# A change to a kernel

A Trainium2 kernel in raw Bass. Each change is traced through the code before it is run; then its result is given, and at the end why.

## The inputs

From the reference program:

~~~python
D_MODEL = 2048
BATCH = 1
SEQ = 256
DEPTH = 1
D_CONV = D_MODEL // 2
CONV_GROUPS = 16
CONV_WIDTH = 3
D_ATTN = D_MODEL - D_CONV
N_HEADS = 8
HEAD_DIM = D_ATTN // N_HEADS
D_MIX = D_CONV + D_ATTN
D_IN = 4 * D_CONV + 4 * D_ATTN
MOBA_BLOCK = 256
MOBA_TOPK = 3
Q_CHUNK = 64
EPS = 1e-6
CTX_LEN = 256
GRID_W = 64
HEAD_DIM_2 = 64
N_Q_HEADS = D_MODEL // (2 * HEAD_DIM_2)
N_KV_HEADS = N_Q_HEADS // 4
ATTN_WIDTH = N_Q_HEADS * HEAD_DIM_2
KV_WIDTH = N_KV_HEADS * HEAD_DIM_2
POOL_WINDOWS = (2, 4, 8, 16)
POOL_GROUPS = len(POOL_WINDOWS)
POOL_WIDTH = D_MODEL - ATTN_WIDTH
POOL_GROUP_DIM = POOL_WIDTH // POOL_GROUPS
MIX_WIDTH = ATTN_WIDTH + POOL_WIDTH
IN_WIDTH = ATTN_WIDTH + 2 * KV_WIDTH + POOL_WIDTH
D_FF = 4 * D_MODEL
WINDOW = 128
BLOCK = 128
ROPE_BASE = 10000.0
N_MOD = 6
NEG_INF = -1e30
_drawn_inputs = setup_inputs
def setup_inputs(seed=0):
    out = dict(first_inputs(seed))
    for name, value in second_inputs(seed + 1).items():
        if name != "x":
            out[name + "_2"] = value
    return out
def setup_inputs(seed=0):
    import zlib
    import numpy as np
    out = dict(_drawn_inputs(seed))
    spreads = {}
    factors = {'ctx_2': 4.045,
     'norm_attn_w_2': 8.0,
     'norm_mlp_w_2': 7.36,
     'attn_sink_2': 8.0,
     'pool_scale_2': 3.065,
     'final_norm_w_2': 2.915}
    for name, (base, spread) in spreads.items():
        noise = np.random.default_rng([zlib.crc32(name.encode()), seed]).standard_normal(out[name].shape)
        drawn = base * np.exp(spread * noise) if base else spread * noise
        out[name] = __import__('jax').numpy.asarray(drawn.astype(out[name].dtype))
    for name, factor in factors.items():
        out[name] = (out[name] * factor).astype(out[name].dtype)
    return out
~~~

## The kernel

This version passes the check below. Parts that the changes do not touch are left out, as marked.

~~~python
from contextlib import ExitStack, contextmanager
import numpy as np
import concourse.bass as bass
from concourse import mybir
ALU = mybir.AluOpType
ACT = mybir.ActivationFunctionType
AX = mybir.AxisListType
F32 = mybir.dt.float32
F32R = mybir.dt.float32r
BF16 = mybir.dt.bfloat16
P = 128
T = 256
D = 2048
KT = D // P
# ... lines 15 to 18 left out
HEADS = 8
CONV_TILES = 8
UNITS_IN, UNITS_OUT = 64, 16
UNITS_KV, UNITS_Q, UNITS_U = 8, 8, 8
MLP_GROUPS = 4
U_OUT1 = UNITS_IN
U_KV = U_OUT1 + UNITS_OUT
U_Q = U_KV + UNITS_KV
U_POOL = U_Q + UNITS_Q
U_OUT2 = U_POOL + UNITS_U
U_MLP = U_OUT2 + UNITS_OUT
UNITS = U_MLP + MLP_GROUPS * 2 * KT
RING = 4
WINDOWS = (2, 4, 8, 16)
PAD = 8
# ... lines 34 to 41 left out
ADA_TILES = 96
SH_A, SC_A, G_A, SH_M, SC_M, G_M = range(0, ADA_TILES, KT)
LAPS = {
# ... lines 45 to 47 left out
    "act q": {"p_turned": 4, "p_copied": 4, "hi_done": 4, "values": 2, "nt_hi": 2, "tile": 2, "es_ready": 2, "probs_ready": 8},
    "act w_out_2": {"sqs": 4, "sq_ready": 4, "hi_done": 8},
# ... lines 50 to 57 stand in the diff
    "dve up": {"seq": 2, "lo_done": 4, "nt": 2, "inB": 2},
    "dve down": {"lo_done": 4},
    "dve last down": {"seq": 2, "lo_done": 4, "sqs": 2, "sq_added": 2},
}
class Turns:
    def __init__(self):
        self.base, self.i, self.per, self.local = {}, None, {}, {}
    def value(self, name, back=0):
# ... lines 66 to 77 left out
    def lap(self, eng, n, name):
        self._close()
        per = LAPS.get(name, {})
        with eng.Fori(0, n) as i:
            self.i, self.per = i, per
            yield i
        assert self.local == per, (name, self.local)
        for name, count in per.items():
            self.base[name] = self.base.get(name, 0) + n * count
        self.i, self.per, self.local = None, {}, {}
def program(nc, t_in, out):
    with ExitStack() as ctx:
        def sb(name, shape, dt=F32):
            return ctx.enter_context(nc.sbuf_tensor(name, shape, dt))
        def sem(name):
            return ctx.enter_context(nc.semaphore(name))
        resid = sb("resid", [P, KT, T])
        actA = sb("actA", [P, KT, 2 * T], F32R)
        actB = sb("actB", [P, KT, 2 * T], F32R)
# ... lines 97 to 99 left out
        ada_raw = sb("ada_raw", [P, 2, 4, 512])
        vec = sb("vec", [P, NVEC])
        adav = sb("adav", [P, 2, ADA_TILES])
        scale_a = sb("scale_a", [P, 2, KT])
        scale_m = sb("scale_m", [P, KT])
        ident = sb("ident", [P, P])
        ones = sb("ones", [P, P])
# ... lines 107 to 112 stand in the diff
        ms = sb("ms", [P, 4])
        rr = sb("rr", [P, 4])
        neg_half = sb("neg_half", [P, 4])
        sqsum = sb("sqsum", [P, T])
        t4 = sb("t4", [P, 4, T])
# ... lines 118 to 123 stand in the diff
        qg, kn, ze = (W[:, i * T:(i + 1) * T] for i in range(4, 7))
        Vt1 = W[:, 1792:2048]
# ... lines 126 to 136 left out
        with nc.sbuf_tensor("x_tok", [P, 2, D], F32) as x_tok, nc.sbuf_tensor("ctx_tok", [P, 2, D], F32) as ctx_tok:
            pass
        with nc.sbuf_tensor("mix1", [P, 4, 8, T], F32) as mix1:
            pass
        y_attn, z_attn, y_conv, z_conv = (mix1[:, i] for i in range(4))
        with nc.sbuf_tensor("actC", [P, KT, 2 * T], F32R) as actC:
            pass
        with nc.sbuf_tensor("blk2", [P, 8192], F32) as blk2:
# ... lines 145 to 157 left out
        ADA = ctx.enter_context(nc.psum_tensor("ADA", [P, 512], F32))
        M = ctx.enter_context(nc.psum_tensor("M", [P, 512], F32))
        S = [ctx.enter_context(nc.psum_tensor(f"S{i}", [P, 512], F32)) for i in range(4)]
# ... lines 161 to 166 stand in the diff
        tok_in, ctxtok_in, resid_in, pool_in, blk2_in = (
            sem(n) for n in ("tok_in", "ctxtok_in", "resid_in", "pool_in", "blk2_in"))
        raw_full = [sem(f"raw_full{i}") for i in range(RING)]
        ada_full = [sem(f"ada_full{i}") for i in range(2)]
        ctx_full = [sem(f"ctx_full{i}") for i in range(4)]
        hi_done = sem("hi_done")
        lo_done = sem("lo_done")
        w_used = sem("w_used")
# ... lines 175 to 180 stand in the diff
        sum_ready = sem("sum_ready")
        sum_taken = sem("sum_taken")
        sq_added = sem("sq_added")
        x_new = sem("x_new")
        c_exp, es_ready = sem("c_exp"), sem("es_ready")
        ms_ready = sem("ms_ready")
        rstd_ready = sem("rstd_ready")
        diag_ready = sem("diag_ready")
        bc_ready = sem("bc_ready")
        nt_ready = sem("nt_ready")
        nt_hi = sem("nt_hi")
        inA, inB, inC = sem("inA"), sem("inB"), sem("inC")
        c_ready, scale_ready = sem("c_ready"), sem("scale_ready")
        const_ready = sem("const_ready")
        scores_ready, negmax_ready, probs_ready, probs_scaled = (sem(n) for n in (
# ... lines 196 to 199 left out
        qk_ready, z_exp, z_used = sem("qk_ready"), sem("z_exp"), sem("z_used")
# ... lines 201 to 206 left out
        block = ctx.enter_context(nc.Block())
        @block.sync
        def _(sp):
            stream, ada_w = t_in["stream"], t_in["w_ada"]
            def weight(slot, n, first=False):
                row = n if isinstance(n, int) else sp.snap(n)
                if not first:
                    free = n - 3 if isinstance(n, int) else sp.snap(n - 3)
# ... lines 215 to 227 stand in the diff
            sp.dma_start(maskb[:], t_in["masks"]).then_inc(small_in, 16)
            sp.dma_start(resid[:], t_in["xT"]).then_inc(resid_in, 16)
# ... lines 230 to 263 stand in the diff
            sp.wait_ge(out_sent, 64)
        def one(i, add=0):
            return slice(i + add, i + add + 1) if isinstance(i, int) else bass.ds(i + add if add else i, 1)
        class At:
            def __init__(self, base, per=0, i=0):
                self.base, self.per, self.i = base, per, i
            def unit(self, j, add=0, times=1):
                v = (self.base + j) * times + add
                return v if isinstance(self.i, int) and not self.i else self.i * (self.per * times) + v
            def loads(self, j, half):
                v = self.base // 2 + 2 + (2 * j + half) // 4
                return v if isinstance(self.i, int) and not self.i else self.i * (self.per // 2) + v
        @block.gpsimd
        def _(pool):
# ... lines 278 to 294 left out
            with pool.Fori(0, 3) as i:
                for s in range(4):
                    pool.wait_ge(inC, i * 4 + s + 1)
                    pool.dma_start(ctx_raw[:, s:s + 1], t_in["ctxT"][:, bass.ds(i * 4 + 4 + s, 1)]).then_inc(ctx_full[s], 16)
            power(13)
            pool.wait_ge(w_used, 2 * U_KV + 8)
            pool.dma_start(inv_count, t_in["inv_count"]).then_inc(blk2_in, 16)
# ... lines 302 to 308 stand in the diff
            power(15)
        @block.tensor
        def _(pe):
            turn = Turns()
            def half_unit(at, j, half, x, ready=None, ready_base=0):
                slot = (2 * j + half) % RING
                pe.wait_ge(lo_done, at.unit(j, 1 + half, 2))
                if half == 0 and not (isinstance(at.i, int) and at.base + j < 2):
                    pe.wait_ge(evac_done, at.unit(j, -1))
                bank = G[j % 2][:, 0:T]
                for n in range(KT // 2):
                    k = half * KT // 2 + n
                    if ready is not None:
                        pe.wait_ge(ready, ready_base + k + 1)
                    cols = slice(n * P, (n + 1) * P)
                    pe.matmul(bank, hi[:, slot, cols], x[:, k, 0:T], start=(k == 0), stop=False, skip_group_check=True)
                    pe.matmul(bank, lo[:, slot, cols], x[:, k, 0:T], start=False, stop=False, skip_group_check=True)
                    m = pe.matmul(bank, hi[:, slot, cols], x[:, k, T:2 * T], start=False, stop=(k == KT - 1),
                                  skip_group_check=True)
                m.then_inc(w_used, 1)
            def unit(at, j, x, ready=None, ready_base=0, ada=None):
                half_unit(at, j, 0, x, ready, ready_base)
                if ada is not None:
                    if ada % KT == 0 and ada > 0:
                        ada_turn()
                    else:
                        ada_rows(ada)
                half_unit(at, j, 1, x, ready, ready_base)
                if ada is not None and ada % KT == 0 and ada > 0:
                    ada_rows(ada)
            def ada_rows(n):
                block, k = divmod(n, KT)
                if n == 0:
# ... lines 342 to 350 stand in the diff
                pe.wait_ge(ada_copied, turn.next("block"))
                for m in range(4):
# ... lines 353 to 358 stand in the diff
                n = turn.next("sum", 1)
                if not (isinstance(n, int) and n == 0):
                    pe.wait_ge(sum_taken, n)
                for c, x in enumerate(tiles):
                    m = pe.matmul(SUMS[:, c:c + 1], x, ones[:, 0:1], start=(c == 0), stop=(c == len(tiles) - 1),
                                  skip_group_check=True)
# ... lines 365 to 368 left out
            def head_scores():
# ... lines 370 to 373 left out
                pe.matmul(S[0][:, T:3 * P], maskb[:, 0], maskb[:, 1], start=False, stop=True,
                          skip_group_check=True).then_inc(scores_ready, 1)
# ... lines 376 to 382 left out
            def head_values():
# ... lines 384 to 386 left out
                pe.matmul(S[3][:, P:T], Vt1[:, P:T], PT1[:, T:3 * P], start=False, stop=True,
                          skip_group_check=True).then_inc(head_ready, 1)
            ss0 = [sq[:, 0, 0:P], sq[:, 0, P:T]]
            ss1 = [sq[:, 1, 0:P], sq[:, 1, P:T]]
# ... lines 391 to 422 stand in the diff
                if tail:
                    broadcast()
# ... lines 425 to 429 left out
                    broadcast(CTX_BC)
            for h in range(CONV_TILES):
# ... lines 432 to 438 stand in the diff
                token_sums(ssum, wait_sq=False)
            def turn_values(y, evacuated, copied):
                pe.wait_ge(evac_done, evacuated)
                pe.wait_ge(v_copied, copied)
                pe.transpose(S[2][:, 0:P], y[:, 0:P], ident[:])
                pe.transpose(S[2][:, P:T], y[:, P:T], ident[:]).then_inc(v_turned, 1)
            def rotate(y, evacuated):
                pe.wait_ge(evac_done, evacuated)
                n = turn.next("rot", 1)
                if not (isinstance(n, int) and n == 0):
# ... lines 449 to 462 stand in the diff
            turn_values(y2[:, 1], U_KV + 4, 9)
            unit(at, 5, actA)
# ... lines 465 to 490 left out
            def tile_values(s):
# ... lines 492 to 495 left out
                pe.wait_ge(rope_done, turn.value("rot"))
                for k in range(4):
                    v = V2 if k < 2 else Vc
                    for h in range(2):
                        g = 128 * s + 64 * h
# ... lines 501 to 507 stand in the diff
                if last:
# ... lines 509 to 517 stand in the diff
                    tile_scores(1 - s)
            turn.base["scaled"] = HEADS
# ... lines 520 to 540 stand in the diff
                if g == 0:
                    pe.wait_ge(pool_in, 16)
                else:
                    pe.wait_ge(inB, KT + 8 + 2 * g)
# ... lines 545 to 568 left out
            for g in range(MLP_GROUPS):
                base = U_MLP + 2 * KT * g
                pair_units(8, base, actA, inA if g == 0 else None, 2 * KT)
# ... lines 572 to 577 stand in the diff
        def _(act):
            turn = Turns()
            def own(event):
                act.wait_ge(event, turn.next(event.name))
            def copy(dst, src):
                return act.activation(dst, src, ACT.Copy)
            def split(at, j, half=1):
                slot = (2 * j + half) % RING
                act.wait_ge(raw_full[slot], at.loads(j, half) * 16)
                act.wait_ge(w_used, at.unit(j, 1 + half, 2))
                copy(hi[:, slot], raw[:, slot]).then_inc(hi_done, 1)
                own(hi_done)
            def evacuated(at, j):
                act.wait_ge(evac_done, at.unit(j, 1))
# ... lines 592 to 597 left out
            def ada_copy(block):
                act.wait_ge(ada_used, (block + 1) * KT)
                copy(adas, ADA[:]).then_inc(ada_copied, 1)
                own(ada_copied)
# ... lines 602 to 710 left out
            act.wait_ge(ctxtok_in, 16)
            for t in range(2):
# ... lines 713 to 729 stand in the diff
            def square(at, j, src):
                n = turn.next("sqs")
# ... lines 732 to 735 left out
            def out_body(at, i, ctx_too):
                for j in range(4):
                    u = bass.ds(i * 4 + j, 1)
                    split(at, j, 0)
                    if ctx_too:
# ... lines 741 to 750 stand in the diff
                own(v_copied)
            at = At(U_KV)
# ... lines 753 to 804 left out
            with turn.lap(act, 3, "act q") as i:
                at = At(U_Q + 2, 2, i)
                slot(at, 0, y2[:, 0], True, True, bass.ds(i, 1), roped=i * 2 + 3)
                slot(at, 1, y2[:, 1], True, True, bass.ds(i + 4, 1), roped=i * 2 + 4)
# ... lines 809 to 815 stand in the diff
                for m in range(2):
                    high(actB[:, 8 + 2 * g + m, 0:T], t4[:, m])
# ... lines 818 to 852 left out
        def _(dve):
            turn = Turns()
            turn.base[sq_added.name] = 2
            def own(event):
                dve.wait_ge(event, turn.next(event.name))
            BC3 = BC.rearrange("p (a t) -> p a t", a=1)
            CTX_BC3 = CTX_BC.rearrange("p (a t) -> p a t", a=1)
            def seq(ins):
                ins.then_inc(dve_seq, 1)
                dve.wait_ge(dve_seq, turn.next("seq"))
            def tt(dst, a, b, op):
                return dve.tensor_tensor(dst, a, b, op)
            def split(at, j, half=1):
                slot = (2 * j + half) % RING
                dve.wait_ge(hi_done, at.unit(j, 5 + half, 2))
                tt(lo[:, slot], raw[:, slot], hi[:, slot], ALU.subtract).then_inc(lo_done, 1)
                own(lo_done)
# ... lines 870 to 873 left out
            def evacuated(at, j):
                dve.wait_ge(evac_done, at.unit(j, 1))
            def low(dst_hi, dst_lo, src, done):
                dve.wait_ge(nt_hi, turn.next("nt"))
                tt(dst_lo, src, dst_hi, ALU.subtract).then_inc(done, 1)
                own(done)
# ... lines 880 to 896 left out
            def norm_tiles(first, n, gain, shift, src=resid):
                for k in range(first, first + n):
                    ins = dve.scalar_tensor_tensor(t4[:, k % 4], src[:, k], gain(k), BC, ALU.mult, ALU.mult)
# ... lines 900 to 908 left out
            def col(name, k=0, n=1):
                a = VEC[name]
                return vec[:, a + k:a + k + n] if isinstance(k, int) else vec[:, bass.ds(k + a, n)]
            def silu(dst):
                dve.wait_ge(z_exp, turn.next("z"))
                seq(dve.tensor_scalar(ze, ze, 1.0, None, ALU.add))
# ... lines 915 to 922 stand in the diff
                    ins = tt(adav[:, r, tiles].rearrange("p (m g) -> p m g", m=4), both[:, r],
# ... lines 924 to 929 stand in the diff
                seq(dve.reduce_max(sm[:, 1:2], S[0][:, P:3 * P], AX.X))
                dve.scalar_tensor_tensor(sm[:, 2:4], sm[:, 0:2], -1.0, sm[:, 4:6], ALU.mult, ALU.mult).then_inc(negmax_ready, 1)
                own(negmax_ready)
            def head_scale():
                dve.wait_ge(probs_ready, turn.value("head"))
                seq(dve.reciprocal(sm[:, 8:10], sm[:, 6:8]))
# ... lines 936 to 952 stand in the diff
                dve.wait_ge(sum_taken, turn.value("sum"))
# ... lines 954 to 959 left out
                dve.wait_ge(bc_ready, turn.value("norm"))
                dve.scalar_tensor_tensor(kn, yk, col("k_gain"), BC, ALU.mult, ALU.mult).then_inc(qk_ready, 1)
                own(qk_ready)
                split(at, 3)
# ... lines 964 to 978 stand in the diff
                split(at, 0)
                if i is not None:
                    low(actB[:, one(i), 0:T], actB[:, one(i), T:2 * T], t4[:, 1:2], inB)
# ... lines 982 to 992 stand in the diff
                seq(dve.scalar_tensor_tensor(qg, upad[:, 1:1 + T], cw[:, 1:2], qg, ALU.mult, ALU.add))
                seq(dve.scalar_tensor_tensor(qg, upad[:, 2:2 + T], cw[:, 2:3], qg, ALU.mult, ALU.add))
                y = y_conv[:, one(j)]
                tt(y, qg.rearrange("p (a t) -> p a t", a=1), yv.rearrange("p (a t) -> p a t", a=1), ALU.mult).then_inc(x_new, 1)
# ... lines 997 to 1001 left out
                if tail:
                    take_sums(ss[:, 4:6], SUMS[:, 0:2])
                    dve.wait_ge(sum_taken, turn.value("sum"))
# ... lines 1005 to 1010 stand in the diff
            dve.wait_ge(small_in, 96)
# ... lines 1012 to 1022 left out
            for r in range(2):
                tt(cpad[:, :, 6 + r], col("c", KT * r, KT), sm[:, KT * r:KT * (r + 1)], ALU.mult).then_inc(c_ready, 1)
                own(c_ready)
            dve.wait_ge(resid_in, 16)
# ... lines 1027 to 1052 stand in the diff
            mean_square(ss[:, 6:8], CONV_TILES * P)
            diagonal(0)
            dve.wait_ge(bc_ready, turn.value("norm"))
            for b in range(4):
# ... lines 1057 to 1061 left out
                for k in (2 * b, 2 * b + 1):
                    low(actB[:, 8 + k, 0:T], actB[:, 8 + k, T:2 * T], t4[:, 1 + k % 2], inB)
            def add_squares(s):
# ... lines 1065 to 1076 stand in the diff
                    dve.tensor_scalar(t4[:, 3:4], t4[:, 2:3], adav[:, 1, u], None,
                                      ALU.add).then_inc(nt_ready, 1)
                    own(nt_ready)
# ... lines 1080 to 1086 stand in the diff
            dve.wait_ge(sum_taken, turn.value("sum"))
            mean_square(ss[:, 8:10], D)
            seq(dve.memset(sqsum[:], 0.0))
            at = At(U_KV)
            def scaled_rope(y, dst, done=None):
# ... lines 1092 to 1095 left out
                dve.wait_ge(rope_done, turn.value("rot"))
                ins = tt(dst, t2a, t2b, ALU.add)
                if done is not None:
                    ins.then_inc(done, 1)
# ... lines 1100 to 1107 stand in the diff
                    dve.wait_ge(bc_ready, turn.value("norm"))
                if n < 4:
# ... lines 1110 to 1131 left out
            def slot(at, s, before, last, sink=None, out_tile=None):
                split(at, s, 0)
                if before:
                    for t in range(2):
                        dve.wait_ge(p_turned, turn.next("p_turned") * 2 + HEADS)
                        dve.tensor_copy(turned[:, 1, :, t * P:(t + 1) * P],
                                        S[2 + t][:].rearrange("p (k t) -> p k t", k=4)).then_inc(p_copied2, 1)
                        own(p_copied2)
                if last:
                    scaled_rope(y2[:, 1 - s], qr, qr_ready)
                    seq(dve.tensor_copy(sm[:, 32:36], sinks[:, sink]))
                if before:
                    low(actB[:, out_tile, 0:T], actB[:, out_tile, T:2 * T], M[:, 0:T].rearrange("p (a t) -> p a t", a=1), inB)
                if last:
                    tile_softmax(1 - s)
                split(at, s)
                if last:
                    tile_scale()
# ... lines 1150 to 1153 left out
            with turn.lap(dve, 3, "dve q") as i:
                at = At(U_Q + 2, 2, i)
                slot(at, 0, True, True, bass.ds(i * 8 + 4, 4), bass.ds(i, 1))
                slot(at, 1, True, True, bass.ds(i * 8 + 8, 4), bass.ds(i + 4, 1))
            at = At(U_POOL)
# ... lines 1159 to 1165 stand in the diff
                if g:
                    dve.wait_ge(pool_ready, g)
                for m in range(2):
                    src, bufs, width, length = upad2[:, m], (wsA, wsB), 1, T + 2 * PAD
                    while width < w:
                        length -= width
                        dst = bufs[0]
                        seq(tt(dst[:, 0:length], src[:, 0:length], src[:, width:width + length], ALU.add))
                        src, bufs, width = dst, bufs[::-1], 2 * width
# ... lines 1175 to 1218 left out
            dve.wait_ge(scale_ready, 3)
            dve.wait_ge(bc_ready, turn.value("norm"))
            for b in range(4):
# ... lines 1222 to 1235 stand in the diff
                    if gate is None:
                        tt(acc[:, u], acc[:, u], summed(at, j), ALU.add).then_inc(evac_done, 1)
                    else:
                        seq(tt(t4[:, 2 + j:3 + j], acc[:, u], summed(at, j), ALU.add))
                        dve.scalar_tensor_tensor(resid[:, u], t4[:, 2 + j:3 + j], gate, resid[:, u], ALU.mult,
                                                 ALU.add).then_inc(evac_done, 1)
                    if splits:
                        split(at, j)
# ... lines 1244 to 1255 stand in the diff
                                 adav[:, 0, bass.ds(i * 2 + G_M + j, 1)])
                    for j in range(2):
# ... lines 1258 to 1316 left out
    up, down = a["w_mlp_up_2"][0], a["w_mlp_down_2"][0]
# ... lines 1318 to 1348 left out
~~~

## The check

Each version is built for the chip and then run in the instruction-level simulator with its race detector on. The run must end, and the outputs must be finite and agree with the reference within bounds. A version can fail by a data race, a semaphore race, a deadlock, NaN or inf, wrong values, a read of memory that it has not written, or a refusal by the build. The simulator fills memory that was never written with NaN and refuses most reads of bytes that still belong to an earlier tile.

## Change 1, to the kernel above

~~~diff
--- before.py
+++ after.py
@@ -50,8 +50,6 @@
     "act up": {"nt_hi": 2, "hi_done": 4},
     "act down": {"hi_done": 4},
     "act last down": {"hi_done": 4, "sqs": 2, "sq_ready": 2},
-    "dve heads": {"head": 1, "seq": 4, "negmax_ready": 1, "lo_done": 8, "probs_scaled": 1, "sum": 2, "sum_taken": 2, "ms_ready": 1, "norm": 1, "diag_ready": 1, "qk_ready": 1, "z": 1},
-    "dve conv": {"seq": 7, "nt_ready": 1, "lo_done": 8, "nt": 1, "inB": 1, "x_new": 1, "z": 1, "sum": 1, "sum_taken": 1},
     "dve w_out": {"seq": 4, "nt_ready": 4, "lo_done": 8, "nt": 4, "inC": 4, "sqs": 4, "sq_added": 4},
     "dve q": {"p_turned": 4, "p_copied2": 4, "rot": 2, "seq": 14, "rope_done": 2, "qr_ready": 2, "nt": 2, "inB": 2, "scores": 8, "negmax_ready": 2, "lo_done": 4, "tile": 2, "probs_scaled": 8},
     "dve w_out_2": {"lo_done": 8, "sqs": 4, "sq_added": 4},
@@ -107,6 +105,7 @@
         sel = sb("sel", [P, 2])
         sel8 = sb("sel8", [P, 8])
         cpad = sb("cpad", [P, KT, 38])
+        part = sb("part", [P, 512])
         maskb = sb("maskb", [P, 4, P], BF16)
         sinks = sb("sinks", [P, 32])
         ss = sb("ss", [P, 12])
@@ -118,6 +117,7 @@
         sq = sb("sq", [P, 2, T])
         sm = sb("sm", [P, 48])
         W = sb("W", [P, 4096])
+        part_m = W[:, 0:2048].rearrange("p (c n) -> p c n", c=4)
         diag, adas = W[:, 3328:3584], W[:, 3584:4096]
         ctx_raw = W[:, 0:1024].rearrange("p (s t) -> p s t", s=4)
         yq, yk, yv, yz = (W[:, i * T:(i + 1) * T] for i in range(4))
@@ -161,6 +161,8 @@
         BC = M[:, 0:T]
         SUMS = S[1][:, 3 * P:3 * P + 4]
         ROT = M[:, T:2 * T]
+        PART = S[1][:, 3 * P + 8:3 * P + 12]
+        PARTS = S[1][:, 0:KT]
         CTX_BC = S[3][:, T:2 * T]
         ORDER = (0, 2, 1, 3)
         small_in = sem("small_in")
@@ -175,6 +177,7 @@
         evac_done = sem("evac_done")
         ada_used = sem("ada_used")
         ada_copied = sem("ada_copied")
+        ada_taken, part_summed, part_added = sem("ada_taken"), sem("part_summed"), sem("part_added")
         ada_summed = sem("ada_summed")
         ada_added = sem("ada_added")
         sq_ready = sem("sq_ready")
@@ -215,13 +218,6 @@
                     sp.wait_ge(lo_done, free)
                 src = stream[row] if isinstance(row, int) else stream[bass.ds(row, 1)].rearrange("a p n -> (a p) n")
                 sp.dma_start(raw[:, slot, :], src).then_inc(raw_full[slot], 16)
-            def ada(n, slot, first=False):
-                row = n if isinstance(n, int) else sp.snap(n)
-                if not first:
-                    free = n - 1 if isinstance(n, int) else sp.snap(n - 1)
-                    sp.wait_ge(ada_used, free)
-                src = ada_w[row] if isinstance(row, int) else ada_w[bass.ds(row, 1)].rearrange("a p n -> (a p) n")
-                sp.dma_start(ada_raw[:, slot].rearrange("p k n -> p (k n)"), src).then_inc(ada_full[slot], 16)
             sp.dma_start(x_tok[:], t_in["x_tok"]).then_inc(tok_in, 16)
             for dst, name in ((vec, "vec"), (ident, "ident"), (ones, "ones"), (sel, "sel"), (sinks, "sinks")):
                 sp.dma_start(dst[:], t_in[name]).then_inc(small_in, 16)
@@ -230,34 +226,47 @@
             for s in range(RING):
                 weight(s, s, first=True)
             sp.dma_start(ctx_tok[:], t_in["ctx_tok"]).then_inc(ctxtok_in, 16)
+            def ada_load(row, slot, event=None, value=0):
+                if event is not None:
+                    sp.wait_ge(event, value if isinstance(value, int) else sp.snap(value))
+                src = ada_w[row] if isinstance(row, int) else ada_w[bass.ds(sp.snap(row), 1)].rearrange("a p n -> (a p) n")
+                sp.dma_start(ada_raw[:, slot].rearrange("p k n -> p (k n)"), src).then_inc(ada_full[slot], 16)
             for n in range(RING, 2 * RING):
                 weight(n % RING, n)
-            ada(0, 0, first=True)
-            ada(1, 1, first=True)
-            with sp.Fori(0, U_KV // 4) as i:
-                for j in range(4):
-                    ada(i * 4 + j + 2, j % 2)
-                    weight(2 * j % RING, i * 8 + 2 * j + 8)
-                    weight((2 * j + 1) % RING, i * 8 + 2 * j + 9)
+            ada_load(0, 0)
+            ada_load(2 * KT, 1)
+            for u in range(U_KV):
+                n = u // 2 + 1
+                if u < U_OUT1 - 2 and u % 2 == 0:
+                    ada_load(n, 0, ada_used, n)
+                elif u < U_OUT1 - 2:
+                    ada_load(2 * KT + n, 1, ada_taken, n)
+                elif u == U_OUT1 - 2:
+                    ada_load(4 * KT, 0, ada_used, 2 * KT)
+                elif u == U_OUT1 - 1:
+                    ada_load(4 * KT + 1, 1, ada_taken, 2 * KT)
+                elif u < U_KV - 2:
+                    e = u - U_OUT1 + 2
+                    ada_load(4 * KT + e, e % 2, ada_used, 2 * KT + e - 1)
+                weight(2 * u % RING, 2 * u + 8)
+                weight((2 * u + 1) % RING, 2 * u + 9)
             with sp.Fori(0, UNITS_KV * 2 // RING) as i:
                 for j in range(RING):
                     weight(j, i * RING + 2 * U_KV + 8 + j)
-            def q_lap(i, more):
-                ada(i * 4 + 82, 0)
-                ada(i * 4 + 83, 1)
-                weight(0, i * 4 + 2 * U_Q + 8)
-                weight(1, i * 4 + 2 * U_Q + 9)
-                if more:
-                    ada(i * 4 + 84, 0)
-                    ada(i * 4 + 85, 1)
-                weight(2, i * 4 + 2 * U_Q + 10)
-                weight(3, i * 4 + 2 * U_Q + 11)
-            with sp.Fori(0, 3) as i:
-                q_lap(i, True)
-            q_lap(3, False)
-            with sp.Fori(0, (2 * UNITS - 2 * U_POOL - 8) // RING) as i:
+            with sp.Fori(0, UNITS_KV * 2 // RING) as i:
                 for j in range(RING):
-                    weight(j, i * RING + 2 * U_POOL + 8 + j)
+                    weight(j, i * RING + 2 * U_KV + 8 + j)
+            with sp.Fori(0, (2 * U_MLP - 2 * U_Q - 8) // RING) as i:
+                for j in range(RING):
+                    weight(j, i * RING + 2 * U_Q + 8 + j)
+            sp.wait_ge(ada_used, 3 * KT)
+            with sp.Fori(0, KT) as i:
+                ada_load(i + 5 * KT, 1, ada_taken, i + 2 * KT)
+                for j in range(RING):
+                    weight(j, i * RING + 2 * U_MLP + j)
+            with sp.Fori(0, (2 * UNITS - 2 * U_MLP - 4 * KT) // RING) as i:
+                for j in range(RING):
+                    weight(j, i * RING + 2 * U_MLP + 4 * KT + j)
             for i in range(4):
                 sp.wait_ge(out_ready, 4 * i + 4)
                 sp.dma_start(out[:, 4 * i:4 * i + 4, :], resid[:, 4 * i:4 * i + 4, :]).then_inc(out_sent, 16)
@@ -302,7 +311,7 @@
             pool.dma_start(rope, t_in["rope"]).then_inc(blk2_in, 16)
             pool.dma_start(rot, t_in["rot"]).then_inc(blk2_in, 16)
             pool.memset(upad2, 0.0).then_inc(sink_ready, 1)
-            pool.wait_ge(ada_used, 96)
+            pool.wait_ge(ada_used, 3 * KT)
             pool.dma_start(pool_w, t_in["pool_w"]).then_inc(pool_in, 16)
             power(14)
             pool.memset(acc, 0.0).then_inc(acc_zero, 1)
@@ -342,9 +351,10 @@
                     pe.wait_ge(c_ready, 2)
                 elif k == 0:
                     pe.wait_ge(ada_added, block)
-                pe.wait_ge(ada_full[n % 2], 16 * (n // 2 + 1))
+                slot, load = (0, n + 1) if n < 2 * KT else (n % 2, 2 * KT + (n - 2 * KT) // 2 + 1)
+                pe.wait_ge(ada_full[slot], 16 * load)
                 for g in range(4):
-                    m = pe.matmul(ADA[32 * g:32 * g + 32, :], cpad[:, 4 * (k % 4) + g, 6 - 2 * (k // 4):38 - 2 * (k // 4)], ada_raw[:, n % 2, g, :],
+                    m = pe.matmul(ADA[32 * g:32 * g + 32, :], cpad[:, 4 * (k % 4) + g, 6 - 2 * (k // 4):38 - 2 * (k // 4)], ada_raw[:, slot, g, :],
                                   start=(k == 0), stop=(k == KT - 1), tile_position=(0, 32 * g), skip_group_check=True)
                 m.then_inc(ada_used, 1)
             def ada_turn():
@@ -353,6 +363,14 @@
                     x = pe.matmul(ADA[:, 8 * m:8 * m + 8], adas[:, m * P:(m + 1) * P], sel8[:], start=(m == 0), stop=(m == 3),
                                   skip_group_check=True)
                 x.then_inc(ada_summed, 1)
+            def part_sums(n):
+                pe.wait_ge(ada_taken, 4 * (n + 1))
+                if n:
+                    pe.wait_ge(part_added, n)
+                for m in range(4):
+                    x = pe.matmul(PART[:, m:m + 1], part[:, m * P:(m + 1) * P], ones[:, 0:1], start=(m == 0), stop=(m == 3),
+                                  skip_group_check=True)
+                x.then_inc(part_summed, 1)
             def token_sums(tiles, wait_sq=True):
                 if wait_sq:
                     pe.wait_ge(sq_ready, turn.next("sq"))
@@ -391,32 +409,36 @@
             ssum = [sqsum[:, 0:P], sqsum[:, P:T]]
             def head_body(h):
                 at, prev = At(4 * h), h > 0
-                unit(at, 0, actA, None if prev else inA, ada=4 * h)
+                unit(at, 0, actA, None if prev else inA, ada=2 * h)
                 if prev:
                     head_scores()
-                unit(at, 1, actA, ada=4 * h + 1)
+                if prev and h % 2 == 0:
+                    part_sums(h // 2 - 1)
+                unit(at, 1, actA)
                 if prev:
                     head_turn()
-                unit(at, 2, actA, ada=4 * h + 2)
+                unit(at, 2, actA, ada=2 * h + 1)
                 if prev:
                     head_values()
                 token_sums(ss0 + ss1)
-                unit(at, 3, actA, ada=4 * h + 3)
+                unit(at, 3, actA)
                 broadcast()
                 if prev:
                     token_sums(ss0)
             def conv_body(h):
                 at, tail = At(4 * h), h == HEADS
-                unit(at, 0, actA, ada=4 * h)
+                unit(at, 0, actA, ada=2 * h)
                 if tail:
                     head_scores()
-                unit(at, 1, actA, ada=4 * h + 1)
+                if h % 2 == 0:
+                    part_sums(h // 2 - 1)
+                unit(at, 1, actA)
                 if tail:
                     head_turn()
-                unit(at, 2, actA, ada=4 * h + 2)
+                unit(at, 2, actA, ada=2 * h + 1)
                 if tail:
                     head_values()
-                unit(at, 3, actA, ada=4 * h + 3)
+                unit(at, 3, actA)
                 if tail:
                     token_sums(ss0)
                 token_sums(ss1)
@@ -432,7 +454,9 @@
                 conv_body(HEADS + h)
             broadcast()
             for n in range(UNITS_OUT):
-                unit(At(U_OUT1), n, actB, inB, ada=U_OUT1 + n)
+                unit(At(U_OUT1), n, actB, inB, ada=2 * KT + n)
+                if n == 1:
+                    part_sums(7)
             def total_sums(n):
                 pe.wait_ge(sq_added, 2 + 16 * n)
                 turn.base["sq"] = turn.value("sq") + 16
@@ -449,14 +473,13 @@
                     pe.wait_ge(rope_done, n)
                 pe.matmul(ROT, rot, y, start=True, stop=True, skip_group_check=True).then_inc(rot_ready, 1)
             at = At(U_KV)
-            half_unit(at, 0, 0, actC, inC)
-            ada_turn()
-            half_unit(at, 0, 1, actC, inC)
+            unit(at, 0, actC, inC)
             total_sums(1)
             half_unit(at, 1, 0, actC)
             broadcast()
             half_unit(at, 1, 1, actC)
             unit(at, 2, actC)
+            ada_turn()
             unit(at, 3, actC)
             turn_values(y2[:, 0], U_KV + 3, 8)
             unit(at, 4, actA, inA, KT)
@@ -501,7 +524,7 @@
                         m = pe.matmul(M[64 * h:64 * h + 64, 0:T], v[:, k % 2, g:g + 64], turned[:, h, k, :],
                                       start=(k == 0), stop=(k == 3), tile_position=(0, 64 * h), skip_group_check=True)
                 m.then_inc(head_ready, 1)
-            def slot(at, s, before, last, ada=None):
+            def slot(at, s, before, last):
                 unit(at, s, actA)
                 if before:
                     tile_turn()
@@ -509,9 +532,6 @@
                     if before:
                         pe.wait_ge(inB, turn.value("values") + KT)
                     rotate(y2[:, 1 - s], at.unit(s))
-                if ada is not None:
-                    ada_rows(ada)
-                    ada_rows(ada + 1)
                 if before:
                     tile_values(s)
                 if last:
@@ -520,21 +540,16 @@
             at = At(U_Q)
             unit(at, 0, actA)
             turn_values(y2[:, 1], U_KV + 8, 11)
-            ada_rows(5 * KT)
-            ada_rows(5 * KT + 1)
             unit(at, 1, actA)
             rotate(y2[:, 0], U_Q + 1)
-            ada_rows(5 * KT + 2)
-            ada_rows(5 * KT + 3)
             pe.wait_ge(v_copied, 12)
             tile_scores(0)
             for n in range(2, UNITS_Q, 2):
                 at = At(U_Q + n)
-                slot(at, 0, True, True, ada=5 * KT + 2 * n)
-                slot(at, 1, True, True, ada=5 * KT + 2 * n + 2)
+                slot(at, 0, True, True)
+                slot(at, 1, True, True)
             at = At(U_POOL)
             slot(at, 0, True, True)
-            ada_turn()
             slot(at, 1, True, False)
             def mix(g):
                 pe.wait_ge(pooled_ready, g + 1)
@@ -572,6 +587,12 @@
                 unit(At(base + KT), 0, actB, inB, KT * (2 + g))
                 unit(At(base + KT), 1, actB)
                 pair_units(7, base + KT + 2, actB)
+                if g == 0:
+                    pe.wait_ge(ada_taken, 3 * KT)
+                    for k in range(KT):
+                        x = pe.matmul(PARTS[:, k:k + 1], part_m[:, k // 4, k % 4 * P:(k % 4 + 1) * P], ones[:, 0:1],
+                                      start=(k == 0), stop=(k == KT - 1), skip_group_check=True)
+                    x.then_inc(part_summed, 1)
             total_sums(3)
             broadcast()
         @block.scalar
@@ -713,17 +734,12 @@
                 act.activation(W[:, 0:D], ctx_tok[:, t], ACT.Square, accum_out=ss[:, 2 + t:3 + t]).then_inc(act_seq, 1)
                 act.wait_ge(act_seq, turn.next("seq"))
             head_body(At(0), None)
-            with turn.lap(act, 3, "act heads") as i:
+            with turn.lap(act, 7, "act heads") as i:
                 head_body(At(4, 4, i), y_attn[:, bass.ds(i, 1)])
-            head_body(At(16), y_attn[:, 3:4], 0)
-            with turn.lap(act, 3, "act heads") as i:
-                head_body(At(20, 4, i), y_attn[:, bass.ds(i + 4, 1)])
-            conv_body(At(32), True, None, 1)
-            with turn.lap(act, 3, "act conv") as i:
+            conv_body(At(32), True, None, 0)
+            with turn.lap(act, 7, "act conv") as i:
                 conv_body(At(36, 4, i), False, i)
-            conv_body(At(48), False, 3, 2)
-            with turn.lap(act, 3, "act conv") as i:
-                conv_body(At(52, 4, i), False, i + 4)
+            ada_copy(1)
             high(actB[:, 7, 0:T], t4[:, 1])
             for k in range(8):
                 high(actB[:, 8 + k, 0:T], t4[:, 1 + k % 2])
@@ -741,10 +757,9 @@
                         high(actC[:, u, 0:T], t4[:, 3:4])
                     square(at, j, (sq[:, j % 2:j % 2 + 1], resid[:, u]))
                     split(at, j)
-            ada_copy(3)
             with turn.lap(act, 4, "act w_out") as i:
                 out_body(At(U_OUT1, 4, i), i, True)
-            ada_copy(4)
+            ada_copy(2)
             def value_copy(dst, count):
                 act.wait_ge(v_turned, count)
                 copy(dst, S[2][:, 0:T].rearrange("p (t n) -> p t n", t=2)).then_inc(v_copied, 1)
@@ -809,7 +824,6 @@
             at = At(U_POOL)
             inner = slice(PAD, PAD + T)
             act.wait_ge(sink_ready, 1)
-            ada_copy(5)
             slot(at, 0, upad2[:, 0, inner], True, True, slice(3, 4))
             slot(at, 1, upad2[:, 1, inner], True, False, slice(7, 8))
             def pool_high(g):
@@ -915,8 +929,8 @@
                 seq(dve.reciprocal(ze, ze))
                 tt(dst, yz.rearrange("p (a t) -> p a t", a=1), ze.rearrange("p (a t) -> p a t", a=1),
                    ALU.mult).then_inc(z_used, 1)
-            def ada_add(block):
-                dve.wait_ge(ada_summed, block + 1)
+            def ada_add(n, block):
+                dve.wait_ge(ada_summed, n + 1)
                 both = ADA[:, 0:32].rearrange("p (g m r) -> p r m g", m=4, r=2)
                 tiles = slice(block * KT, (block + 1) * KT)
                 for r in range(2):
@@ -924,6 +938,27 @@
                              col("b_ada", block * KT, KT).rearrange("p (m g) -> p m g", m=4), ALU.add)
                 ins.then_inc(ada_added, 1)
                 own(ada_added)
+            def ada_take(dst, load):
+                dve.wait_ge(ada_full[1], 16 * load)
+                k = (load - 1) % 4 * 4
+                for m in range(4):
+                    w, c = ada_raw[:, 1, m, :], cpad[:, k + m, 6:7]
+                    if k + m == 0:
+                        seq(dve.tensor_scalar(dst, w, c, None, ALU.mult))
+                    elif m < 3:
+                        seq(dve.scalar_tensor_tensor(dst, w, c, dst, ALU.mult, ALU.add))
+                    else:
+                        dve.scalar_tensor_tensor(dst, w, c, dst, ALU.mult, ALU.add).then_inc(ada_taken, 1)
+                        own(ada_taken)
+            def part_take(n):
+                if n % 4 == 0 and n:
+                    dve.wait_ge(part_summed, n // 4)
+                ada_take(part[:], n + 1)
+            def part_add(n):
+                dve.wait_ge(part_summed, n + 1)
+                at = 2 * KT + 4 * n
+                tt(adav[:, 0, at:at + 4], PART, col("b_ada", at, 4), ALU.add).then_inc(part_added, 1)
+                own(part_added)
             def head_max():
                 dve.wait_ge(scores_ready, turn.next("head"))
                 dve.reduce_max(sm[:, 0:1], S[0][:, 0:P], AX.X)
@@ -936,17 +971,19 @@
                 dve.tensor_scalar(P1[:, 0:P], P1[:, 0:P], sm[:, 8:9], None, ALU.mult)
                 dve.tensor_scalar(P1[:, P:3 * P], P1[:, P:3 * P], sm[:, 9:10], None, ALU.mult).then_inc(probs_scaled, 1)
                 own(probs_scaled)
-            def head_body(at, prev, h, block=None):
+            def head_body(n):
+                at, prev, h = At(4 * n), n > 0, slice(n, n + 1)
                 split(at, 0, 0)
-                if block is not None:
-                    ada_add(block)
                 if prev:
                     head_max()
                 split(at, 0)
                 if prev:
                     head_scale()
                 split(at, 1, 0)
+                part_take(2 * n)
                 split(at, 1)
+                if prev and n % 2 == 0:
+                    part_add(n // 2 - 1)
                 split(at, 2, 0)
                 take_sums(sm[:, 36:40], SUMS, add=False)
                 split(at, 2)
@@ -964,15 +1001,17 @@
                 silu(z_attn[:, h])
                 if prev:
                     take_sums(ss[:, 4:6], SUMS[:, 0:2])
+                part_take(2 * n + 1)
             def attn_tile(i, i_read):
                 seq(dve.scalar_tensor_tensor(t4[:, 0:1], y_attn[:, i_read], col("attn_gain", i), BC3, ALU.mult, ALU.mult))
                 tt(t4[:, 1:2], t4[:, 0:1], z_attn[:, i_read], ALU.mult).then_inc(nt_ready, 1)
                 own(nt_ready)
-            def conv_body(at, tail, j, i, block=None):
+            def conv_body(j):
+                at, tail, i = At(4 * HEADS + 4 * j), j == 0, j - 1 if j else None
+                n = HEADS + j
                 split(at, 0, 0)
-                if block is not None:
-                    ada_add(block)
                 if tail:
+                    ada_add(0, 0)
                     head_max()
                 if i is not None:
                     attn_tile(i, one(i))
@@ -982,11 +1021,14 @@
                 if tail:
                     head_scale()
                 split(at, 1, 0)
+                part_take(2 * n)
                 evacuated(at, 1)
                 tt(upad[:, 2:2 + T], yk, yq, ALU.mult)
                 w = VEC["conv_w"]
                 seq(dve.tensor_copy(cw, vec[:, w + 3 * j:w + 3 * j + 3] if isinstance(j, int) else vec[:, bass.ds(j * 3 + w, 3)]))
                 split(at, 1)
+                if n % 2 == 0:
+                    part_add(n // 2 - 1)
                 split(at, 2, 0)
                 evacuated(at, 2)
                 seq(dve.tensor_scalar(qg, upad[:, 0:T], cw[:, 0:1], None, ALU.mult))
@@ -1005,6 +1047,7 @@
                     mean_square(ss[:, 4:6], HEADS * HD1)
                     diagonal(0)
                 take_sums(ss[:, 6:8], SUMS[:, 0:2])
+                part_take(2 * n + 1)
                 if tail:
                     dve.wait_ge(bc_ready, turn.value("norm"))
             dve.wait_ge(const_ready, 5)
@@ -1027,26 +1070,14 @@
             dve.wait_ge(bc_ready, 1)
             for b in range(4):
                 norm_tiles(4 * b, 4, lambda k: col("gain1", k), None)
-            head_body(At(0), False, slice(0, 1))
+            head_body(0)
             dve.wait_ge(act_seq, 4)
             mean_square(ss[:, 2:4], D)
             diagonal(0)
-            with turn.lap(dve, 3, "dve heads") as i:
-                head_body(At(4, 4, i), True, bass.ds(i + 1, 1))
-            head_body(At(16), True, slice(4, 5), 0)
-            with turn.lap(dve, 3, "dve heads") as i:
-                head_body(At(20, 4, i), True, bass.ds(i + 5, 1))
-            conv_body(At(32), True, 0, None, 1)
-            for r in range(2):
-                dve.scalar_tensor_tensor(scale_a[:, r], adav[:, r, SC_A:SC_A + KT], 1.0, col("norm_attn", 0, KT), ALU.add,
-                                         ALU.mult).then_inc(scale_ready, 1)
-                own(scale_ready)
-            with turn.lap(dve, 3, "dve conv") as i:
-                conv_body(At(36, 4, i), False, i + 1, i)
-            conv_body(At(48), False, 4, 3, 2)
-            with turn.lap(dve, 3, "dve conv") as i:
-                conv_body(At(52, 4, i), False, i + 5, i + 4)
-            dve.wait_ge(scale_ready, 2)
+            for n in range(1, HEADS):
+                head_body(n)
+            for n in range(CONV_TILES):
+                conv_body(n)
             attn_tile(7, slice(7, 8))
             low(actB[:, 7:8, 0:T], actB[:, 7:8, T:2 * T], t4[:, 1:2], inB)
             dve.wait_ge(sum_taken, turn.value("sum"))
@@ -1065,12 +1096,20 @@
                 dve.wait_ge(sq_ready, turn.next("sqs") + 2 * HEADS + CONV_TILES)
                 tt(sqsum[:], sqsum[:], sq[:, s], ALU.add).then_inc(sq_added, 1)
                 own(sq_added)
-            def out_lap(at, i, block=None):
+            def modulation_ready():
+                ada_add(1, 1)
+                for r in range(2):
+                    dve.scalar_tensor_tensor(scale_a[:, r], adav[:, r, SC_A:SC_A + KT], 1.0, col("norm_attn", 0, KT), ALU.add,
+                                             ALU.mult).then_inc(scale_ready, 1)
+                    own(scale_ready)
+            def out_lap(at, i, first=False):
                 for j in range(4):
                     u = bass.ds(i * 4 + j, 1) if not isinstance(i, int) else slice(i * 4 + j, i * 4 + j + 1)
                     split(at, j, 0)
-                    if j == 0 and block is not None:
-                        ada_add(block)
+                    if j == 0 and first:
+                        modulation_ready()
+                    if j == 2 and first:
+                        part_add(7)
                     tt(resid[:, u], resid[:, u], summed(at, j), ALU.add).then_inc(evac_done, 1)
                     dve.wait_ge(ctx_full[j], i * 16 + 16)
                     seq(dve.scalar_tensor_tensor(t4[:, 2:3], ctx_raw[:, j:j + 1], scale_a[:, 1, u], CTX_BC3, ALU.mult, ALU.mult))
@@ -1080,7 +1119,7 @@
                     split(at, j)
                     low(actC[:, u, 0:T], actC[:, u, T:2 * T], t4[:, 3:4], inC)
                     add_squares(j % 2)
-            out_lap(At(U_OUT1), 0, 3)
+            out_lap(At(U_OUT1), 0, True)
             with turn.lap(dve, 3, "dve w_out") as i:
                 out_lap(At(U_OUT1 + 4, 4, i), i + 1)
             take_sums(ss[:, 8:10], SUMS[:, 0:2], add=False)
@@ -1100,8 +1139,8 @@
                     own(done)
             for n in range(UNITS_KV):
                 split(at, n, 0)
-                if n == 0:
-                    ada_add(4)
+                if n == 4:
+                    ada_add(2, 4)
                 split(at, n)
                 if n == 0:
                     diagonal(0)
@@ -1159,7 +1198,6 @@
             inner = slice(PAD, PAD + T)
             dve.wait_ge(sink_ready, 1)
             slot(at, 0, True, True, slice(28, 32), slice(3, 4))
-            ada_add(5)
             slot(at, 1, True, False, None, slice(7, 8))
             def window(g):
                 w = WINDOWS[g]
@@ -1222,14 +1260,12 @@
                 norm_tiles(4 * b, 4, lambda k: scale_m[:, k:k + 1], lambda k: adav[:, 0, SH_M + k:SH_M + k + 1])
             for g in range(MLP_GROUPS):
                 base = U_MLP + 2 * KT * g
-                with turn.lap(dve, 8, "dve up") as i:
-                    for j in range(2):
-                        at, u = At(base, 2, i), bass.ds(i * 2 + j, 1)
-                        split(at, j, 0)
-                        evacuated(at, j)
-                        seq(tt(t4[:, 2 + j], t4[:, j], t4[:, j], ALU.mult))
-                        split(at, j)
-                        low(actB[:, u, 0:T], actB[:, u, T:2 * T], t4[:, 2 + j:3 + j], inB)
+                def up(at, j, u):
+                    split(at, j, 0)
+                    evacuated(at, j)
+                    seq(tt(t4[:, 2 + j], t4[:, j], t4[:, j], ALU.mult))
+                    split(at, j)
+                    low(actB[:, u, 0:T], actB[:, u, T:2 * T], t4[:, 2 + j:3 + j], inB)
                 def down(at, j, u, splits, gate):
                     if splits:
                         split(at, j, 0)
@@ -1244,12 +1280,27 @@
                     if gate is not None:
                         add_squares(j)
                 if g == 0:
+                    for n in range(KT):
+                        up(At(base + n // 2 * 2), n % 2, slice(n, n + 1))
+                        if n % 2 == 1:
+                            ada_take(part_m[:, n // 8], 2 * KT + KT // 2 + n // 2 + 1)
                     dve.wait_ge(acc_zero, 1)
-                if g < MLP_GROUPS - 1:
+                    for n in range(KT):
+                        down(At(base + KT + n // 2 * 2), n % 2, slice(n, n + 1), True, None)
+                        if n % 2 == 1:
+                            ada_take(part_m[:, 2 + n // 8], 2 * KT + KT // 2 + KT // 2 + n // 2 + 1)
+                else:
+                    with turn.lap(dve, 8, "dve up") as i:
+                        for j in range(2):
+                            up(At(base, 2, i), j, bass.ds(i * 2 + j, 1))
+                if g == 1:
+                    dve.wait_ge(part_summed, 9)
+                    seq(tt(adav[:, 0, G_M:G_M + KT], PARTS, col("b_ada", G_M, KT), ALU.add))
+                if 0 < g < MLP_GROUPS - 1:
                     with turn.lap(dve, 8, "dve down") as i:
                         for j in range(2):
                             down(At(base + KT, 2, i), j, bass.ds(i * 2 + j, 1), True, None)
-                else:
+                elif g:
                     with turn.lap(dve, 7, "dve last down") as i:
                         for j in range(2):
                             down(At(base + KT, 2, i), j, bass.ds(i * 2 + j, 1), True,
~~~

### Trace

1. Hunks in order.
- LAPS: drops "dve heads" and "dve conv".
- Buffers: adds `part` (2 KiB a partition) and view `part_m` = W columns 0..2047.
- PSUM: `PART` = S[1] columns 392..395, `PARTS` = S[1] columns 0..15.
- Semaphores: `ada_taken`, `part_summed`, `part_added`.
- SP: `ada` becomes `ada_load`; the ada schedule and the weight loops are rewritten over `raw`, `raw_full`, `ada_raw`, `ada_full`.
- Pool: its wait moves from 96 to 3*KT.
- PE: `ada_rows` slot and load numbers, `part_sums`, fewer ada rows per body, a 16-column sum in MLP group 0.
- ACT: laps of 7, `ada_copy` calls 0..2.
- DVE: `ada_take`, `part_take`, `part_add`, unrolled heads and conv, `modulation_ready`, unrolled MLP group 0.

2. Constants: U_OUT1=64, U_KV=80, U_Q=88, U_POOL=96, U_OUT2=104, U_MLP=120, UNITS=248. Half-units number 496, so `stream` rows 0..495 should be consumed in order, row n in slot n%4.

3. Ada loads, slot 0. `ada_load(0, 0)` is load 1. u=0 loads row 1 after `ada_used` 1; u=60 loads row 31 after 31, giving 32 loads. u=62 loads row 64 after `ada_used` 32. PE asks for load n+1 for n<32, then for n=32 slot 0 load 33. These agree.

4. Ada loads, slot 1. Row 32 is load 1; u=1 loads row 33 after `ada_taken` 1; u=61 loads row 63 after 31; u=63 loads row 65 after 32, as load 33. PE n=33 asks slot 1 load 33. For u=64..77, e=2..15, row 64+e waits `ada_used` 32+e-1, which frees the slot last used by PE index 32+e-2. This closes with the line `ada_load(4 * KT + e, e % 2, ada_used, 2 * KT + e - 1)`.

5. Could SP starve DVE here? At u=1 SP waits for `ada_taken` 1, which `part_take(0)` gives after half 2; rows 0..9 are already issued. At u=61 it waits for 31, given by `part_take(30)` in n=15 after half 122; rows through 129 are issued. At u=63 it waits for 32, given after half 127; rows through 133 are issued. No cycle.

6. Part sums. `part_take(4)` at n=2 waits `part_summed` 1. PE gives it in head 2, after unit 8 and `ada_taken` 4, which `part_take(3)` gave at the end of head 1. PE's unit 8 needs halves 16 and 17; DVE splits both before `part_take(4)`. The `part_add(0)` after `split(at, 1)` then frees PART. The eighth set is summed after OUT unit 1, and `part_add(7)` runs at j==2, after DVE has split unit 1. Progress holds.

7. Does `part_add` read S[1] while PE writes that bank? `token_sums` in a head follows unit 2, whose splits follow `part_add` on DVE, so that pair is ordered. `head_turn` follows unit 1, and can run beside `part_add`; its banks are in lines left out, so this stays undecided.

8. Weight loads by SP, by hand. The prologue gives rows 0..7. The u loop gives `2 * u + 8` and `2 * u + 9`, u=0..79: rows 8..167. The next loop, an unchanged context line, is `with sp.Fori(0, UNITS_KV * 2 // RING)` with `weight(j, i * RING + 2 * U_KV + 8 + j)`: 4 trips, rows 168..183.

9. The following loop is an added one with the same bound and the same row expression. Is the first one removed somewhere? In the diff the first stands as context, and the removed lines are `q_lap` and the U_POOL loop. The hunk header says 47 new lines, and counting the context and added lines gives 47 with both loops in place. So rows 168..183 are issued twice.

10. After it comes `(2 * U_MLP - 2 * U_Q - 8) // RING` = 56/4 = 14 trips, rows 184..239; then 16 trips, rows 240..303; then 48 trips, rows 304..495. All rows were already covered without the second KV loop. Each slot gets four surplus loads.

11. Does the slot wait protect the surplus load? `weight` waits `lo_done` >= n-3. Row 183, the last of the first loop, waits 180: halves 0..179 are split. Slot 0 then holds, or is still receiving, row 180, issued after `lo_done` 177. The surplus load of row 168 waits only for `lo_done` 165, long met, and goes at once into slot 0.

12. What orders that write against half 180? ACT's `copy(hi[:, slot], raw[:, slot])` and DVE's `tt(lo[:, slot], raw[:, slot], hi[:, slot], ALU.subtract)` for half 180 finish at `lo_done` 181, which SP has not waited for. SP also never waits on `raw_full[0]`, so the two DMA writes of rows 180 and 168 are unordered as well. The Trainium skill's page "DMA: Bandwidth & Descriptors" says two DMAs on the same engine or queue are not ordered in their writes, and that only a wait on the first's completion semaphore orders them. Nothing closes this.

13. Slots 1 to 3 repeat it: rows 169, 170, 171 wait 166, 167, 168 and overwrite rows 181, 182, 183. The remaining surplus trips wait at most 180, met already, so all sixteen surplus loads go out with no further pause.

14. Side effects: `raw_full[slot]` gets +16 from several loads in flight, so a wait for load k can be met by mixed increments. `loads` still counts one load per row, so later halves would also take old rows. Both follow from the same loop. No starvation arises, since the counts only run ahead.

15. Remaining places. `ada_add(0, 0)`, `(1, 1)`, `(2, 4)` write shift, scale and gate tiles; `part_add(0..7)` writes tiles 32..63, SH_M and SC_M; the last PARTS sum writes G_M. In MLP group 0, loads 41..56 in slot 1 match 8 loads for rows 65..79 odd plus 32 before, then 16 more. SP's `ada_taken` wait i+32 starts at 32, and the first MLP load follows `ada_used` 48. Operands are SBUF or PSUM on DVE and PE, which is legal. The `part` space total cannot be formed from the printed lines.

16. Weighing: the duplicated KV weight loop is certain on every schedule, and its first surplus DMA overwrites a `raw` slot still being filled or read. The unordered write comes before the semaphore mix-up or any wrong output. The forecast is a data race on `raw`, with the `raw_full` semaphore race as the nearest alternative.

Verdict before the run: it fails with a data race (chance of passing: 3 in 100).

### Result

The version failed with a data race.

~~~text
PsumBankConflict: PSUM bank conflict (core 0): DVE READ(S1) and the earlier PE WRITE(S1) both use PSUM bank 5, partitions 0-31, and nothing orders them: the earlier instruction is PE instruction #594 and engine DVE is only synchronized with PE instructions through #535.
Prior Instruction I-1564 :  PE Matmult out=[dt.float32@S1_set+385:[[512, 128], [1, 1]]] in=[dt.float32@ones_set:[[128, 128], [1, 1]], dt.float32@sq_set+128:[[512, 128], [1, 128]]] start_tensor_calc=False stop_tensor_calc=False tile_size=(128, 128) tile_position=(0, 0) 
Current Instruction I-11585 : DVE TensorTensor wait:S[part_summed]>=1 out=[dt.float32@adav_set+32:[[192, 128], [1, 4]]] in=[dt.float32@S1_set+392:[[512, 128], [1, 4]], dt.float32@vec_set+122:[[242, 128], [1, 4]]] op=AluOpType.add  update:S[part_added]++1
~~~

## Trying a fix

The message: `part_add(0)` reads `S1` columns 392 up after `part_summed` 1, while PE #594 writes column 385, the second matmul of `token_sums(ss0 + ss1)`. DVE's `hi_done` wait of 5 makes `split` run four halves ahead; `split(at, 1)` orders DVE only after unit 1, likely #535. Unit 2 is split already, so step 7's ordering fails. Putting `PART` in that bank without a PE wait set it off. PE must wait on `part_added` before its next S1 write; an earlier `part_add` keeps that wait off ACT's left-out order. Two further slips: steps 8 to 11's duplicate loop goes, and MLP lap 1 waits for `ada_taken` 33 before issuing rows 244 to 247, which DVE splits before giving it. Weights must precede that load.

~~~diff
--- before.py
+++ after.py
@@ -254,7 +254,4 @@
                 for j in range(RING):
                     weight(j, i * RING + 2 * U_KV + 8 + j)
-            with sp.Fori(0, UNITS_KV * 2 // RING) as i:
-                for j in range(RING):
-                    weight(j, i * RING + 2 * U_KV + 8 + j)
             with sp.Fori(0, (2 * U_MLP - 2 * U_Q - 8) // RING) as i:
                 for j in range(RING):
@@ -262,7 +259,7 @@
             sp.wait_ge(ada_used, 3 * KT)
             with sp.Fori(0, KT) as i:
-                ada_load(i + 5 * KT, 1, ada_taken, i + 2 * KT)
                 for j in range(RING):
                     weight(j, i * RING + 2 * U_MLP + j)
+                ada_load(i + 5 * KT, 1, ada_taken, i + 2 * KT)
             with sp.Fori(0, (2 * UNITS - 2 * U_MLP - 4 * KT) // RING) as i:
                 for j in range(RING):
@@ -416,4 +413,6 @@
                     part_sums(h // 2 - 1)
                 unit(at, 1, actA)
+                if prev and h % 2 == 0:
+                    pe.wait_ge(part_added, h // 2)
                 if prev:
                     head_turn()
@@ -434,4 +433,6 @@
                     part_sums(h // 2 - 1)
                 unit(at, 1, actA)
+                if h % 2 == 0:
+                    pe.wait_ge(part_added, h // 2)
                 if tail:
                     head_turn()
@@ -981,8 +982,8 @@
                     head_scale()
                 split(at, 1, 0)
+                if prev and n % 2 == 0:
+                    part_add(n // 2 - 1)
                 part_take(2 * n)
                 split(at, 1)
-                if prev and n % 2 == 0:
-                    part_add(n // 2 - 1)
                 split(at, 2, 0)
                 take_sums(sm[:, 36:40], SUMS, add=False)
@@ -1022,4 +1023,6 @@
                     head_scale()
                 split(at, 1, 0)
+                if n % 2 == 0:
+                    part_add(n // 2 - 1)
                 part_take(2 * n)
                 evacuated(at, 1)
@@ -1028,6 +1031,4 @@
                 seq(dve.tensor_copy(cw, vec[:, w + 3 * j:w + 3 * j + 3] if isinstance(j, int) else vec[:, bass.ds(j * 3 + w, 3)]))
                 split(at, 1)
-                if n % 2 == 0:
-                    part_add(n // 2 - 1)
                 split(at, 2, 0)
                 evacuated(at, 2)
~~~

PE now cannot write S1 again until DVE has read `PART`, and `part_add` needs only unit 1's first half from PE, so the wait should not deadlock. Weight rows run 0 to 495 once each, and in MLP group 0 the rows of a pair go out before the load that waits on that pair. The main risk is a left-out user of S1 or of W columns 0 to 2047 that the new buffers meet. A pass is likelier than not. Chance of passing: 66 in 100.

The patched version passed the check.

The pass confirms that the three edits together leave no conflict the check finds; none was tested alone, and the patched version was not run on a chip. The `part_added` wait cures the fault. In later conv bodies it could follow unit 3. "MLP lap 1 waits" is a stall only once the duplicate goes: its four surplus increments per slot covered it. ACT's order stays a guess at left-out lines.

## Why change 1 failed

The deciding rule is the check's, and the Trainium skill's PSUM page agrees: a PE write and a DVE read of one bank and quadrant at once, even at disjoint columns, raise `PSUM_COLLISION` and can return wrong data. Before the change, `pe.wait_ge(sum_taken, n)` held each new write of `SUMS` behind DVE's read of the last; `part_sums` waits on `part_added` only before the next write of `PART`, and in head 2 nothing made PE's next write of `SUMS` wait for DVE's read of `PART`. On a chip the fault would show only when the two accesses overlap in time.

The trace in hindsight. The forecast was right, but by a wrong cause: steps 8 to 13 and 16 blame `raw`, while the message names S1.

Step 7 met the pair and closed it falsely: "whose splits follow `part_add` on DVE, so that pair is ordered". Unit 10 needs `lo_done` 22, reached by the split call for unit 8, half 1, before `part_add(0)`. Its `head_turn` doubt rested on left-out lines and stays open.

Step 5 has the same slip: it numbers halves by the split call, but the calls for halves 2, 122 and 127 split rows 6, 126 and 131. Those rows are among the ones it counts as issued, so its conclusion holds. Step 16 forecast the race on `raw`; the S1 conflict, in head 2, precedes rows 168 to 183.

Step 15 misnames tiles, without effect on the forecast. Tiles 32..63 are G_A and SH_M, not "SH_M and SC_M", and the three `ada_add` calls write SH_A, SC_A and SC_M, so none writes a gate. It also stops at the first MLP load. With each row loaded once, lap i=1 waits for `ada_taken` 33 while DVE needs rows 244 to 247 to give it. Step 14's "No starvation arises" holds only because the duplicate's increments run ahead.

The duplicate rows 168..183 recount correctly. Neither that fault nor the stall was run by itself. The patched version has one KV loop, then 184..239, 240..303 and 304..495, with each MLP lap's weights ahead of its ada load.

To carry over. When a new PSUM result shares a bank and quadrant with other columns, check each read and write of those columns against every access to the result by a different engine, and compute from the actual wait values how far the producer may run ahead, since a split call may serve a later unit.
